# A change to a kernel

A Trainium2 kernel in raw Bass. Each change is traced through the code before it is run; then its result is given, and at the end why.

## The inputs

From the reference program:

~~~python
D_MODEL = 2048
BATCH = 1
SEQ = 512
DEPTH = 1
CHUNK = 64
SSM_WIDTH = D_MODEL // 2
SSM_GROUP = 16
N_SSM_GROUPS = SSM_WIDTH // SSM_GROUP
SSM_STATE = 64
DT_MIN = 1e-3
DT_MAX = 1e-1
HEAD_DIM = 64
N_HEADS = (D_MODEL // 2) // HEAD_DIM
N_KV_HEADS = max(1, N_HEADS // 8)
Q_PER_KV = N_HEADS // N_KV_HEADS
ATTN_WIDTH = N_HEADS * HEAD_DIM
KV_WIDTH = N_KV_HEADS * HEAD_DIM
WINDOW = 128
WINDOW_CHUNKS = WINDOW // CHUNK
KEY_BLOCK = WINDOW_CHUNKS * CHUNK
D_FF = -(-8 * D_MODEL // (3 * 256)) * 256
OFF_U = 0
OFF_Q = OFF_U + SSM_WIDTH
OFF_K = OFF_Q + ATTN_WIDTH
OFF_V = OFF_K + KV_WIDTH
OFF_GA = OFF_V + KV_WIDTH
OFF_GB = OFF_GA + D_MODEL
IN_WIDTH = OFF_GB + D_MODEL
RMS_EPS = 1e-6
NEG_INF = -1e30
kernel_name = 'hybrid_s5_swa_sink_chunk_encoder'
_drawn_inputs = setup_inputs
def setup_inputs(seed: int = 0) -> dict:
    key = jax.random.key(seed)
    ks = jax.random.split(key, 24)
    f32 = jnp.float32
    def nrm(k, shape, scale):
        return jax.random.normal(k, shape, f32) * scale
    nl, g, p, c = DEPTH, N_SSM_GROUPS, SSM_STATE, SSM_GROUP
    n_idx = jnp.arange(p, dtype=f32)
    return {
        'x': nrm(ks[0], (BATCH, SEQ, D_MODEL), 1.0),
        'norm1_g': 1.0 + nrm(ks[1], (nl, D_MODEL), 0.01),
        'w_in': nrm(ks[2], (nl, D_MODEL, IN_WIDTH), D_MODEL ** -0.5),
        'lam_re': -0.5 + nrm(ks[3], (nl, g, p), 0.01),
        'lam_im': math.pi * n_idx + nrm(ks[4], (nl, g, p), 0.01),
        'log_dt': jax.random.uniform(ks[5], (nl, g), f32, math.log(DT_MIN), math.log(DT_MAX)),
        'b_re': nrm(ks[6], (nl, g, p, c), c ** -0.5),
        'b_im': nrm(ks[7], (nl, g, p, c), c ** -0.5),
        'c_re': nrm(ks[8], (nl, g, c, p), p ** -0.5),
        'c_im': nrm(ks[9], (nl, g, c, p), p ** -0.5),
        'd_skip': nrm(ks[10], (nl, g, c), 1.0),
        'w_glu': nrm(ks[11], (nl, SSM_WIDTH, SSM_WIDTH), SSM_WIDTH ** -0.5),
        'b_glu': nrm(ks[12], (nl, SSM_WIDTH), 0.01),
        'sinks': nrm(ks[13], (nl, N_HEADS), 1.0),
        'w_a': nrm(ks[14], (nl, SSM_WIDTH, D_MODEL), SSM_WIDTH ** -0.5),
        'w_b': nrm(ks[15], (nl, ATTN_WIDTH, D_MODEL), ATTN_WIDTH ** -0.5),
        'w_o': nrm(ks[16], (nl, D_MODEL, D_MODEL), D_MODEL ** -0.5),
        'norm2_g': 1.0 + nrm(ks[17], (nl, D_MODEL), 0.01),
        'w_gate': nrm(ks[18], (nl, D_MODEL, D_FF), D_MODEL ** -0.5),
        'w_up': nrm(ks[19], (nl, D_MODEL, D_FF), D_MODEL ** -0.5),
        'w_down': nrm(ks[20], (nl, D_FF, D_MODEL), D_FF ** -0.5),
        'normf_g': 1.0 + nrm(ks[21], (D_MODEL,), 0.01),
    }
def setup_inputs(seed=0):
    import zlib
    import numpy as np
    out = dict(_drawn_inputs(seed))
    spreads = {}
    factors = {'norm1_g': 8.0,
     'lam_re': 64.0,
     'b_re': 2.934,
     'b_im': 2.974,
     'c_re': 2.954,
     'c_im': 2.958,
     'b_glu': 60.434,
     'sinks': 3.484,
     'norm2_g': 31.38,
     'normf_g': 30.548}
    for name, (base, spread) in spreads.items():
        noise = np.random.default_rng([zlib.crc32(name.encode()), seed]).standard_normal(out[name].shape)
        drawn = base * np.exp(spread * noise) if base else spread * noise
        out[name] = __import__('jax').numpy.asarray(drawn.astype(out[name].dtype))
    for name, factor in factors.items():
        out[name] = (out[name] * factor).astype(out[name].dtype)
    return out
~~~

## The kernel

This version passes the check below. Parts that the changes do not touch are left out, as marked.

~~~python
import math
from contextlib import ExitStack
import numpy as np
import concourse.bass as bass
from concourse import mybir
F32 = mybir.dt.float32
F32R = mybir.dt.float32r
ACT = mybir.ActivationFunctionType
ALU = mybir.AluOpType
AX = mybir.AxisListType
P = 128
D = 2048
T = 512
TT = T // P
KT = D // P
HALF = 1024
HT = HALF // P
IN_W = 6400
OFF_Q, OFF_K, OFF_V, OFF_GATE = 1024, 2048, 2176, 2304
DFF = 5632
UNIT = KT * P
NG, GC, NS = 64, 16, 64
L = 8
M = T // L
GP = NG // 2
GB = 8
SCAN = 7
NBLK = GP // GB
# ... lines 29 to 31 left out
KEYS = 128
FB, FT = 4, 11
DK = [4, 4, 3]
NB = D // 512
EPS = 1e-6
# ... lines 37 to 42 left out
U_GATE = 18
U_GLU = 50
U_AB = 54
U_O = 70
U_FF = 86
FB_UNITS = 2 * FT + NB * len(DK)
U_END = U_FF + FB * FB_UNITS
class Chain:
    def __init__(self, eng, sem):
        self.eng, self.sem, self.base, self.n, self.saved = eng, sem, 0, 0, []
    def count(self, ins):
        ins.then_inc(self.sem, 1)
# ... lines 55 to 64 left out
def build(nc, x, norm1_g, w_in, lam_re, lam_im, log_dt, b_re, b_im, c_re, c_im, d_skip, w_glu, b_glu,
# ... lines 66 to 68 left out
    with ctx:
# ... lines 70 to 80 left out
        act_hi = at("act_hi", [P, KT, T], 48, F32R)
        act_lo = at("act_lo", [P, KT, T], 80, F32R)
        ident = at("ident", [P, P], 112)
        vec_t = at("vec_t", [P, 48], 112.5)
        b_half = at("b_half", [P, HT], 112.6875)
        stat = at("stat", [P, 4, TT], 112.71875)
# ... lines 87 to 93 left out
        ssq_p = at("ssq_p", [P, 2, TT], 113)
        a8 = at("a8", [P, 2, 2, GP], 113.5)
        A = 114
        xt = at("xt", [P, TT, D], A)
        x1 = at("x1", [P, TT, D], A)
# ... lines 99 to 140 left out
        zz = at("zz", [P, HT, T], A + 64)
# ... lines 142 to 146 left out
        xn = at("xn", [P, TT, D], A + 32)
# ... lines 148 to 152 left out
        xg = at("xg", [P, TT, D], 48)
        bank = [ctx.enter_context(nc.psum_tensor(f"bank{i}", [P, 512], F32)) for i in range(8)]
# ... lines 155 to 159 left out
        x_here = [sem(f"x_here{t}") for t in range(TT)]
# ... lines 161 to 163 left out
        ssq_ready, var_ready = sem("ssq_ready"), sem("var_ready")
        root_ready, rstd_ready = sem("root_ready"), sem("rstd_ready")
        xa_ready = sem("xa_ready")
        xn_ready = sem("xn_ready")
        tr_done = sem("tr_done")
# ... lines 169 to 187 left out
        y_arg, y_tanh, zz_ready = sem("y_arg"), sem("y_tanh"), sem("zz_ready")
        zhi_ready, zlo_ready = sem("zhi_ready"), sem("zlo_ready")
# ... lines 190 to 194 left out
        xres_here, normf_here = sem("xres_here"), sem("normf_here")
        tok_done = sem("tok_done")
        tok_free = sem("tok_free")
# ... lines 198 to 200 left out
        by_g_ready = sem("by_g_ready")
        out_ready, out_st = sem("out_ready"), sem("out_st")
# ... lines 203 to 206 left out
        x_v = x[0].rearrange("(t p) n -> p t n", p=P)
# ... lines 208 to 210 left out
        def arrived(q, p):
            return 16 * q + 16
# ... lines 213 to 216 left out
        def _(sp):
# ... lines 218 to 221 left out
            for t in range(TT):
                sp.dma_start(xt[:, t, :], x_v[:, t, :]).then_inc(x_here[t], 16)
            def load(u, p, src, dst, first=False):
                if not first:
                    sp.wait_ge(lo_ready, u - 1)
                sp.dma_start(dst, src).then_inc(raw_here[p], 16)
            def load_in(b, first=False):
                cols = [b * P, b * P + NBLK * P, b * (2 * P) + OFF_Q, b * (2 * P) + (OFF_Q + P)]
# ... lines 230 to 261 left out
            with sp.Fori(0, 8) as j:
                for i in range(2):
                    cols = bass.ds(j * (2 * P) + i * P, P)
                    load(U_AB + 2 * j + i, i, wa_v[:, :, cols], slot(raw, i, P)[:, 0:HT])
                    sp.dma_start(slot(raw, i, P)[:, HT:KT], wb_v[:, :, cols]).then_inc(raw_here[i], 16)
# ... lines 267 to 281 left out
            sp.wait_ge(out_st, 16 * TT)
        @block.gpsimd
        def _(pool):
            own = Chain(pool, pool_own)
            pool.wait_ge(x_here[TT - 1], 16)
# ... lines 287 to 327 left out
            v.tensor_tensor(b_sb[:, 1], b_sb[:, 1], t0, ALU.add).then_inc(b_scaled, 1)
# ... lines 329 to 377 left out
            pool.wait_ge(zz_ready, HT)
# ... lines 379 to 383 left out
            with pool.Fori(1, 8) as j:
                for i in range(2):
                    pool.wait_ge(mrg_ready, 2 * j + i - 1)
                    apart(pool)
# ... lines 388 to 394 stand in the diff
            for n in range(NB):
                cols = slice(512 * n, 512 * n + 512)
                for t in range(TT):
                    pool.wait_ge(tok_free, 4 + NB * TT * FB + TT * n + t + 1)
                    pool.tensor_tensor(xg[:, t, cols], x1[:, t, cols], normf[:, cols], ALU.mult
                                       ).then_inc(by_g_ready, 1)
        @block.scalar
        def _(act):
            run = nc.scalar.activation
            def hi(q, p, here, n=UNIT):
                act.wait_ge(raw_here[p], here)
                act.wait_ge(units_done, 2 * q + (p + 1))
# ... lines 407 to 424 stand in the diff
                act.dma_start(vec_raw[r0:r0 + n, :], v.rearrange("(k p) -> k p", p=P)).then_inc(const_here, 16)
            act.dma_start(sink_raw[:, :], sinks[0].partition_broadcast(P)).then_inc(const_here, 16)
            act.wait_ge(dt_here, 48)
            run(dt_r[:, :], dt_r[:, :], ACT.Exp).then_inc(dt_exp, 1)
            act.wait_ge(mag_arg, 1)
            run(lam[:, 2], lam[:, 2], ACT.Exp).then_inc(mag_ready, 1)
            act.wait_ge(ang_ready, 1)
            run(lam[:, 5], lam[:, 4], ACT.Sin, scale=0.5)
# ... lines 433 to 449 stand in the diff
                    if first and i == 0:
                        for e in (2, 3, 0, 1):
                            act.wait_ge(par_t, 2 + (e + 2) % 4)
                            run((b_sb if e < 2 else c_sb)[:, e % 2].rearrange("p g c -> p c g"),
                                bank[2 + e][:, :].rearrange("p (c g) -> p c g", g=GP), ACT.Copy).then_inc(par_out, 1)
                    run(u_p[:, i].rearrange("p s m -> p m s"), bank[i][:, :].rearrange("p (m s) -> p m s", s=L),
                        ACT.Copy).then_inc(read_out, 1)
                step(2)
                run(q_t[:, 2 * b, :], bank[0][:, :], ACT.Copy).then_inc(read_out, 1)
                for e in range(4):
                    act.wait_ge(bint_done, 4 * b + (e + 1))
                    run(bin_t[:, e // 2, 4 * (e % 2):4 * (e % 2) + 4, :],
                        bank[2 + e][:, :].rearrange("p (g w) -> p g w", w=P), ACT.Copy).then_inc(bint_ready, 1)
# ... lines 463 to 467 left out
                for e in range(2):
                    run(k_row[:, 4 * e:4 * e + 4, 7 * GC:], bank[6 + e][0:GP, :].rearrange("p (g w) -> p g w", w=P),
                        ACT.Copy).then_inc(krow_ready, 1)
                step(3)
                run(q_t[:, 2 * b + 1, :], bank[1][:, :], ACT.Copy).then_inc(read_out, 1)
                act.wait_ge(x_done, b + 1)
                for r in range(2):
                    run(state[:, :, r, bass.ds(b * GB, GB)].rearrange("p m g -> p g m"),
                        bank[2 + r][:, :].rearrange("p (g m) -> p g m", m=M), ACT.Copy).then_inc(state_in, 1)
# ... lines 477 to 482 left out
            run(k_pad[0:64, 0, CH:], bank[0][0:64, :], ACT.Copy).then_inc(kv_ev, 1)
            run(k_pad[64:P, 1, CH:], bank[0][64:P, :], ACT.Copy).then_inc(read_out, 1)
# ... lines 485 to 489 left out
            hi(9, 0, arrived(9, 0))
            unit_done(8, 1)
            run(v_t[:, CH:], bank[1][:, :], ACT.Copy).then_inc(read_out, 1)
            def load_y(t):
                h, b = t // NBLK, t % NBLK
                if t == 0:
                    act.wait_ge(y_stored, 16 * L * NBLK)
                elif t >= 2:
                    act.wait_ge(zz_ready, t - 1)
# ... lines 499 to 504 stand in the diff
                    hi(q0 + (i + 1) // 2, (i + 1) % 2, arrived(q0 + (i + 1) // 2, 0))
                    if z is not None:
                        if z + i == 0:
                            load_y(0)
# ... lines 509 to 514 stand in the diff
                    act.wait_ge(read_out, 4 * n + (U_GATE + i + 3))
                    act.dma_start(gate_s[4 * n + i], gate_o[:, i % 2, :]).then_inc(gate_st[i % 2], 16)
                    if z is not None:
                        act.wait_ge(y_arg, z + i + 1)
                        run(g_v[:, i % 2, :], g_v[:, i % 2, :], ACT.Tanh, scale=GELU_C).then_inc(y_tanh, 1)
                gate(0)
                act.wait_ge(scores_done, n + 1)
                run(v_c[:, :], bank[6][:, 0:P], ACT.Copy).then_inc(vc_ready, 1)
                act.wait_ge(neg_ready, n + 1)
                for j in range(PAIRS):
                    run(prob[:, j, :], score[:, j, :], ACT.Exp, bias=neg_max[:, j:j + 1], accum_out=den[:, j:j + 1])
                run(sink_e[:, :], sink_e[:, :], ACT.Exp).then_inc(exps, 1)
# ... lines 527 to 542 left out
            def y_part(b, h):
                act.wait_ge(y_done, 2 * b + (h + 1))
                run(y_sb[:, h], bank[7][:, :].rearrange("p (g m) -> p g m", m=M), ACT.Copy).then_inc(y_ev, 1)
            gates(0, first=True)
            with act.Fori(1, CH_Y) as n:
                gates(n)
            with act.Fori(CH_Y, CH_Z) as n:
# ... lines 550 to 558 stand in the diff
                run(yb_hi[:, 4 * e:4 * e + 4, :], q_t[:, 4 * e:4 * e + 4, :], ACT.Copy).then_inc(ybhi_ready, 1)
            for i in range(2):
                act.wait_ge(gate_st[i], 16 * 16)
            for i in range(4):
                u = U_GLU + i
                if i > 0:
                    hi((u + 1) // 2, (u + 1) % 2, arrived((u + 1) // 2, 0) + (16 if u + 1 == U_AB else 0))
# ... lines 566 to 572 left out
                for e in range(2):
                    n = 2 * i + e
                    act.wait_ge(glu_m, n + 1)
                    run(ya_hi[:, n, :], g_v[:, e, :], ACT.Copy, scale=0.25).then_inc(yahi_ready, 1)
            def merge(j, last=False):
                q = U_AB // 2 + j
                for i in range(2):
                    if i == 0:
                        hi(q, 1, 32 * j + (arrived(U_AB // 2, 1) + 16))
                    elif last:
                        hi(q + 1, 0, arrived(q + 1, 0) + 128)
                    else:
                        hi(q + 1, 0, 32 * j + (arrived(U_AB // 2, 0) + 48))
                    act.wait_ge(mrg_ready, 2 * j + (i + 1))
                    run(act_hi[:, 2 * j + i, :], mrg[:, i, :], ACT.Copy, scale=0.5).then_inc(mhi_ready, 1)
            with act.Fori(0, 7) as j:
                merge(j)
# ... lines 590 to 615 stand in the diff
                            q = q0 + FT + 3 * n + (u + 1) // 2
# ... lines 617 to 644 stand in the diff
        def _(dve):
            v = nc.vector
            own = Chain(dve, dve_own)
            def lo(u, p, n=UNIT):
# ... lines 649 to 666 stand in the diff
                v.tensor_scalar(lam[:, 3, h], lam[:, 1, h], dt_r[:, h:h + 1], None, ALU.mult)
            for h in range(2):
                ins = v.tensor_scalar(lam[:, 2, h], lam[:, 0, h], dt_r[:, h:h + 1], None, ALU.mult)
            ins.then_inc(mag_arg, 1)
            dve.wait_ge(mag_arg, 1)
            own(v.tensor_scalar(lam[:, 4], lam[:, 3], 1.0 / (2.0 * math.pi), ROUND, ALU.mult, ALU.add))
            own(v.tensor_scalar(lam[:, 7], lam[:, 4], -ROUND, None, ALU.add))
            for part in TWO_PI:
                own(v.scalar_tensor_tensor(lam[:, 3], lam[:, 7], -part, lam[:, 3], ALU.mult, ALU.add))
# ... lines 676 to 682 left out
            own(v.tensor_scalar(lam[:, 3], lam[:, 8], -1.0, None, ALU.add))
            own(v.tensor_tensor(lam[:, 4], lam[:, 0], lam[:, 0], ALU.mult))
            own(v.tensor_tensor(lam[:, 5], lam[:, 1], lam[:, 1], ALU.mult))
            own(v.tensor_tensor(lam[:, 4], lam[:, 4], lam[:, 5], ALU.add))
            own(v.reciprocal(lam[:, 12], lam[:, 4]))
            for out_, (i0, i1), (i2, i3), op in ((10, (3, 0), (9, 1), ALU.add), (11, (9, 0), (3, 1), ALU.subtract)):
# ... lines 689 to 691 left out
                ins = v.tensor_tensor(lam[:, out_], lam[:, 7], lam[:, 12], ALU.mult)
                if out_ == 10:
                    own(ins)
# ... lines 695 to 707 stand in the diff
            dve.wait_ge(const_here, 80)
# ... lines 709 to 715 stand in the diff
                    return tile[:, r, bass.ds(b * GB, GB), :]
                def pw(r, l0, n):
                    return powers[:, l0:l0 + n, r, bass.ds(b * GB, GB)].rearrange("p l g -> p g l")
                def product(out_, a, ar, pr, n, l0):
# ... lines 720 to 726 stand in the diff
                else:
                    dve.wait_ge(k_done, b)
                    dve.wait_ge(tab_stored, 48 * b)
# ... lines 730 to 733 left out
                own(v.tensor_tensor(cout[:, 0], cout[:, 0], ct, ALU.subtract))
                own(product(ct, c_sb, 1, 0, L + 1, 0))
                own(product(cout[:, 1], c_sb, 0, 1, L + 1, 0))
                v.scalar_tensor_tensor(cout[:, 1].rearrange("p g l c -> p (g l c)"),
                                       cout[:, 1].rearrange("p g l c -> p (g l c)"), -1.0, tmp[:, :],
                                       ALU.mult, ALU.subtract).then_inc(tab_c, 1)
# ... lines 740 to 753 left out
                v.tensor_tensor(b_in[:, 1], b_in[:, 1], bt, ALU.add).then_inc(tab_b, 1)
# ... lines 755 to 770 left out
            def gelu_arg(t):
                i = t % 2
                dve.wait_ge(yin_here[i], 32 * (t // 2 + 1))
                own(v.scalar_tensor_tensor(y_in[:, i, :], u_in[:, i, :], vec_t[:, 32 + t:33 + t], y_in[:, i, :],
                                           ALU.mult, ALU.add))
                own(v.tensor_tensor(g_v[:, i, :], y_in[:, i, :], y_in[:, i, :], ALU.mult))
                own(v.tensor_scalar(g_v[:, i, :], g_v[:, i, :], 0.044715, 1.0, ALU.mult, ALU.add))
                v.tensor_tensor(g_v[:, i, :], g_v[:, i, :], y_in[:, i, :], ALU.mult).then_inc(y_arg, 1)
            def gelu(t):
                i = t % 2
                dve.wait_ge(y_tanh, t + 1)
                v.scalar_tensor_tensor(zz[:, t, :].rearrange("p (m t) -> p t m", t=L),
# ... lines 783 to 788 stand in the diff
                    lo(u0 + i + 1, (i + 1) % 2)
                    if z is not None:
                        if i > 0:
# ... lines 792 to 798 left out
                for e in range(2):
                    own(v.tensor_tensor(score[:, 4 * e:4 * e + 4, :],
                                        bank[2 + e][:, :].rearrange("p (j w) -> p j w", w=KEYS),
                                        bias[:, 4 * e:4 * e + 4, :], ALU.add))
                if first:
# ... lines 804 to 806 left out
                own(v.tensor_tensor(sink_e[:, :], sink[:, :], row_max[:, :], ALU.subtract))
# ... lines 808 to 810 left out
                own(v.tensor_tensor(den[:, :], den[:, :], sink_e[:, :], ALU.add))
                own(v.reciprocal(den[:, :], den[:, :]))
                v.tensor_tensor(prob[:, :, :], prob[:, :, :], den[:, :].unsqueeze(2).to_broadcast([P, PAIRS, KEYS]),
# ... lines 814 to 819 stand in the diff
                if z is not None:
                    gelu(z + 3)
            attend(0, True)
            with dve.Fori(1, CH_Z) as n:
                own.enter(n - 1, 7)
                attend(n)
# ... lines 826 to 835 stand in the diff
                part = slice(4 * e, 4 * e + 4)
                v.tensor_tensor(yb_lo[:, part, :], q_t[:, part, :], yb_hi[:, part, :].bitcast(F32), ALU.subtract
                                ).then_inc(yblo_ready, 1)
            for i in range(2):
                dve.wait_ge(gate_st[i], 16 * 16)
            for i in range(4):
                u = U_GLU + i
                if i > 0:
                    lo(u + 1, (u + 1) % 2)
                for e in range(2):
# ... lines 846 to 850 left out
                    v.scalar_tensor_tensor(g_v[:, e, :], g_v[:, e, :], 1.0, zz[:, n, :], ALU.add, ALU.mult
                                           ).then_inc(glu_m, 1)
                for e in range(2):
                    n = 2 * i + e
# ... lines 855 to 860 stand in the diff
                    u = 2 * j + (U_AB + i)
                    lo(u + 1, (i + 1) % 2)
                    dve.wait_ge(gin_here[i], 32 * j + 32)
                    dve.wait_ge(units_done, u + 3)
                    own(v.scalar_tensor_tensor(mrg[:, i, :], gate_in[:, i, 0, :], 1.0, bank[i][:, :],
                                               ALU.add, ALU.mult))
                    v.scalar_tensor_tensor(gate_in[:, i, 1, :], gate_in[:, i, 1, :], 1.0, bank[2 + i][:, :],
                                           ALU.add, ALU.mult).then_inc(read_out, 1)
                    dve.wait_ge(read_out, u + 3)
                    v.tensor_tensor(mrg[:, i, :], mrg[:, i, :], gate_in[:, i, 1, :], ALU.add).then_inc(mrg_ready, 1)
                    dve.wait_ge(mhi_ready, 2 * j + (i + 1))
                    v.scalar_tensor_tensor(act_lo[:, 2 * j + i, :], mrg[:, i, :], 0.5,
                                           act_hi[:, 2 * j + i, :].bitcast(F32), ALU.mult, ALU.subtract
                                           ).then_inc(mlo_ready, 1)
                own.leave(8, 2)
            def add_tile(t, n, w, done):
                if t < TT - 1:
                    dve.wait_ge(tok_done, 3 * done + (t + 1))
                else:
                    dve.wait_ge(units_done, w)
                cols = bass.ds(n * 512, 512)
                v.tensor_tensor(x1[:, t, cols], x1[:, t, cols], bank[4 + t][:, :], ALU.add).then_inc(tok_free, 1)
# ... lines 883 to 917 stand in the diff
                    lo(2 * j + u0 + 2, 0)
                    dve.wait_ge(units_done, 2 * j + u0 + 4)
                    dve.wait_ge(ff_read, t + 2)
                    v.tensor_tensor(ff_m[:, :], ff_m[:, :], bank[1][:, :], ALU.mult).then_inc(up_read, 1)
                    dve.wait_ge(up_read, t + 2)
                    dve.wait_ge(ffhi_ready, t + 1)
# ... lines 924 to 929 stand in the diff
                            x_ = 3 * i + e
                            if not (very_last and x_ == 5):
                                lo(6 * n + (x_ + 1) + u0 + 2 * FT, (x_ + 1) % 2, DK[2] * 512 if e == 1 else UNIT)
                        c = 2 * n + i
                        w, done = 6 * n + (3 * i + 3 + 2) + u0 + 2 * FT, f * NB + 2 * n + (i + NB)
# ... lines 935 to 941 stand in the diff
                    down(0)
                    down(1, True)
# ... lines 944 to 950 stand in the diff
        def _(pe):
            mm = nc.tensor.matmul
            def three(out_, a_hi, a_lo, b_hi, b_lo, first, last):
                mm(out_, a_hi, b_hi, start=first, stop=False)
                mm(out_, a_hi, b_lo, start=False, stop=False)
                return mm(out_, a_lo, b_hi, start=False, stop=last)
            def unit_here(u):
                pe.wait_ge(lo_ready, u + 1)
            def tile_unit(u, p, out_):
                unit_here(u)
                for k in range(KT):
                    ins = three(out_, slot(w_hi, p, P)[:, k], slot(w_lo, p, P)[:, k], act_hi[:, k], act_lo[:, k],
                                k == 0, k == KT - 1)
                ins.then_inc(units_done, 1)
# ... lines 965 to 988 stand in the diff
            for i in range(4):
                ins = nc.tensor.transpose(bank[0][:, i * GP:(i + 1) * GP],
                                          lam[:, 8 + i].rearrange("g h p -> g (h p)"), ident[0:GP, 0:GP])
            ins.then_inc(par_t, 1)
            pe.wait_ge(const_here, 80)
# ... lines 994 to 1000 stand in the diff
                for c in range(GC):
                    if i < 2:
                        src = par[:, i].rearrange("g h (p c) -> g (h p) c", c=GC)[:, :, c]
                    else:
                        src = par[:, i].rearrange("g a n -> g (a n)")[:, c * P:(c + 1) * P]
                    ins = nc.tensor.transpose(bank[2 + i][:, c * GP:(c + 1) * GP], src, ident[0:GP, 0:GP])
                ins.then_inc(par_t, 1)
            def mixer_inputs(b, first=False):
                for i in range(3):
                    if not (first and i == 0):
                        in_unit(4 * b + i, i % 2)
                pe.wait_ge(tab_b, b + 1)
                for e in range(4):
                    for g in range(4):
                        ins = nc.tensor.transpose(bank[2 + e][:, g * P:(g + 1) * P],
                                                  b_in[:, e // 2, 4 * (e % 2) + g].rearrange("p l c -> p (l c)"),
                                                  ident[:, :])
                    ins.then_inc(bint_done, 1)
                for g in range(GB):
                    for r in range(2):
                        ins = mm(bank[6 + g // 4][0:GP, (g % 4) * P:(g % 4 + 1) * P], bb_pad[:, r, g, :],
                                 cout[:, r, g, 0:L, :].rearrange("p l c -> p (l c)"), start=r == 0, stop=r == 1)
                ins.then_inc(k_done, 1)
# ... lines 1024 to 1026 left out
                for h in range(2):
                    for g in range(GB):
                        for r in range(2):
                            ins = mm(bank[2 + r][64 * h:64 * h + 64, g * M:(g + 1) * M],
                                     bin_t[:, r, g, 64 * h:64 * h + 64], u2[:, GB * h + g, :], start=True, stop=True)
                ins.then_inc(x_done, 1)
# ... lines 1033 to 1037 left out
            def gates(n, y=None):
                u0 = 4 * n + U_GATE
# ... lines 1040 to 1042 left out
                for j in range(PAIRS):
                    for e in range(2):
                        rows = slice(64 * e, 64 * e + 64)
                        ins = mm(bank[2 + j // 4][rows, (j % 4) * KEYS:(j % 4 + 1) * KEYS], q_c[rows, j, :],
                                 k_c[rows, j // 4, :], start=True, stop=True)
                ins.then_inc(scores_done, 1)
# ... lines 1049 to 1053 left out
                for j in range(PAIRS):
                    ins = nc.tensor.transpose(bank[4 + j // 4][:, (j % 4) * P:(j % 4 + 1) * P], prob[:, j, :],
                                              ident[:, :])
                    if j % 4 == 3:
                        ins.then_inc(pt_done, 1)
# ... lines 1059 to 1063 left out
                for kv in range(2):
                    for e in range(2):
                        ins = mm(bank[6][64 * e:64 * e + 64, 256 * kv:256 * kv + 256], v_c[:, 64 * kv:64 * kv + 64],
                                 prob_t[:, 4 * kv:4 * kv + 4, 64 * e:64 * e + 64], start=True, stop=True)
                ins.then_inc(pv_done, 1)
            def y_part(b, h):
# ... lines 1070 to 1075 left out
                for g in range(GB):
# ... lines 1077 to 1079 left out
                    ins = mm(o, cy[rows, 1, g, :], st_c[rows, 1, g, :], start=False, stop=True)
                ins.then_inc(y_done, 1)
# ... lines 1082 to 1087 left out
            for i in range(4):
# ... lines 1089 to 1091 left out
                for k in range(HT):
                    if i == 0:
                        pe.wait_ge(zlo_ready, k + 1)
                    for e in range(2):
                        cols = slice(e * P, (e + 1) * P)
                        ins = three(bank[2 * e + p][:, :], slot(w_hi, p, 256)[:, k, cols],
                                    slot(w_lo, p, 256)[:, k, cols], act_hi[:, k], act_lo[:, k], k == 0, k == HT - 1)
                ins.then_inc(units_done, 1)
            pe.wait_ge(yblo_ready, 2)
            with pe.Fori(0, 8) as j:
                for i in range(2):
# ... lines 1103 to 1105 left out
                    for e, (a_hi, a_lo) in ((1, (yb_hi, yb_lo)), (0, (ya_hi, ya_lo))):
                        if e == 0:
                            pe.wait_ge(yalo_ready, HT)
                        for k in range(HT):
                            ins = three(bank[2 * e + i][:, :], slot(w_hi, i, P)[:, HT * e + k],
                                        slot(w_lo, i, P)[:, HT * e + k], a_hi[:, k], a_lo[:, k], k == 0, k == HT - 1)
                    ins.then_inc(units_done, 1)
            def tok_unit(u, p, kt0, kn, s_hi, s_lo, first, last, w):
                unit_here(u)
                for t in range(TT):
                    if first:
                        pe.wait_ge(tok_free, w + (t + 1))
                    for k in range(kn):
                        toks = slice(t * P, (t + 1) * P)
                        ins = three(bank[4 + t][:, :], s_hi[:, kt0 + k, toks], s_lo[:, kt0 + k, toks],
                                    slot(w_hi, p, 512)[:, k], slot(w_lo, p, 512)[:, k],
                                    first and k == 0, last and k == kn - 1)
                    if t == TT - 1:
                        ins.then_inc(units_done, 1)
                    elif last:
                        ins.then_inc(tok_done, 1)
            with pe.Fori(0, NB) as n:
# ... lines 1128 to 1134 stand in the diff
                if not first:
                    pe.wait_ge(ff_read, f * FT + j + 1)
                    tile_unit(2 * j + u0, 0, bank[0][:, :])
                pe.wait_ge(up_read, f * FT + j + 1)
                tile_unit(2 * j + u0 + 1, 1, bank[1][:, :])
            def ff_down(f):
                u0 = f * FB_UNITS + U_FF
                with pe.Fori(0, 2) as n:
                    for i in range(2):
                        for e in range(3):
                            x_ = 3 * i + e
                            pe.wait_ge(fflo_ready, f * FT + min(4 * e + 4, FT))
# ... lines 1147 to 1163 left out
    return np.ascontiguousarray(b.transpose(1, 2, 0, 3).reshape(P, PAIRS, KEYS), dtype=np.float32)
# ... lines 1165 to 1179 left out
~~~

## The check

Each version is built for the chip and then run in the instruction-level simulator with its race detector on. The run must end, and the outputs must be finite and agree with the reference within bounds. A version can fail by a data race, a semaphore race, a deadlock, NaN or inf, wrong values, a read of memory that it has not written, or a refusal by the build. The simulator fills memory that was never written with NaN and refuses most reads of bytes that still belong to an earlier tile.

## Change 1, to the kernel above

~~~diff
--- before.py
+++ after.py
@@ -388,7 +388,8 @@
                     for e in range(2):
                         pool.dma_start(gate_in[:, i, e, :], gate_s[2 * j + (16 * e + i)]).then_inc(gin_here[i], 16)
             pool.wait_ge(units_done, 2 + U_O)
-            pool.dma_start(x1[:, :, :], x_v).then_inc(xres_here, 16)
+            for t in range(TT):
+                pool.dma_start(x1[:, t, :], x_v[:, t, :]).then_inc(xres_here, 16)
             pool.wait_ge(mlo_ready, KT)
             pool.dma_start(normf[:, :], normf_g.partition_broadcast(P)).then_inc(normf_here, 16)
             pool.wait_ge(normf_here, 16)
@@ -407,18 +408,26 @@
                 run(w_hi[:, p, 0:n], raw[:, p, 0:n], ACT.Copy).then_inc(hi_ready, 1)
             def unit_done(q, p):
                 act.wait_ge(units_done, 2 * q + (p + 3))
-            def square(src, t):
-                run(act_lo[:, 4 * t:4 * t + 4, :].rearrange("p k n -> p (k n)"), src[:, t, :], ACT.Square,
-                    accum_out=stat[:, 0, t:t + 1]).then_inc(ssq_ready, 1)
-            def transposed(c, g0):
+            def square(src, t, cols, scratch, sums):
+                run(scratch, src[:, t, cols], ACT.Square, accum_out=sums[:, t:t + 1]).then_inc(ssq_ready, 1)
+            def early_squares(c, src, scratch):
+                for t in range(TT):
+                    act.wait_ge(tok_free, 4 + NB * TT * (FB if c == 2 else 0) + TT * (NB - 2) + t + 1)
+                    square(src, t, slice(0, D - 512), scratch[:, t, 0:D - 512], ssq_p[:, 0])
+            def norm_tile(c, t, dst, done):
+                act.wait_ge(var_ready, TT * c + t + 1)
+                run(stat[:, 2, t:t + 1], stat[:, 1, t:t + 1], ACT.Sqrt).then_inc(root_ready, 1)
+                act.wait_ge(rstd_ready, TT * c + t + 1)
+                src = x1 if c == 1 else dst
+                run(dst[:, t, HALF:], src[:, t, HALF:], ACT.Copy, scale=stat[:, 3, t:t + 1]).then_inc(done, 1)
+            def transposed(c, g0, q, here):
                 for k in range(KT):
                     act.wait_ge(tr_done, c * KT + k + 1)
                     run(act_hi[:, k, :], bank[1 + k % 7][:, :], ACT.Copy, scale=vec_t[:, g0 + k:g0 + k + 1]
                         ).then_inc(nhi_ready, 1)
-            def roots(c):
-                act.wait_ge(var_ready, c + 1)
-                run(stat[:, 2, :], stat[:, 1, :], ACT.Sqrt).then_inc(root_ready, 1)
-                act.wait_ge(rstd_ready, c + 1)
+                    if k == KT // 2:
+                        hi(q, 1, here)
+            scratch = act_lo[:, :, :].rearrange("p (t k) n -> p t (k n)", t=TT)
             act.dma_start(ident[:, :], ident_c[:, :]).then_inc(ident_here, 16)
             for r0, v, n in ((0, norm1_g[0], KT), (16, norm2_g[0], KT),
                              (32, d_skip[0].rearrange("g c -> (g c)"), HT), (40, b_glu[0], HT)):
@@ -433,17 +442,16 @@
             run(lam[:, 6], lam[:, 4], ACT.Sin).then_inc(sin_ready, 1)
             for t in range(TT):
                 act.wait_ge(x_here[t], 16)
-                square(xt, t)
-            roots(0)
-            for t in (2, 3):
-                run(xt[:, t, HALF:], xt[:, t, HALF:], ACT.Copy, scale=stat[:, 3, t:t + 1]).then_inc(xn_ready, 1)
+                square(xt, t, slice(0, D), scratch[:, t], stat[:, 0])
+                norm_tile(0, t, xt, xn_ready)
             hi(0, 0, arrived(0, 0))
             act.wait_ge(vec_ready, 1)
             run(b_half[:, :], vec_t[:, 40:48], ACT.Copy, scale=0.5).then_inc(read_out, 2)
-            transposed(0, 0)
+            transposed(0, 0, 0, arrived(0, 1))
             def mixer_inputs(b, first):
                 def step(i):
-                    hi(2 * b + (i + 1) // 2, (i + 1) % 2, arrived(2 * b + (i + 1) // 2, 0))
+                    if not (first and i == 0):
+                        hi(2 * b + (i + 1) // 2, (i + 1) % 2, arrived(2 * b + (i + 1) // 2, 0))
                     unit_done(2 * b + i // 2, i % 2)
                 for i in range(2):
                     step(i)
@@ -499,6 +507,10 @@
                 for dst, src in ((y_in, y_s), (u_in, u_s)):
                     act.dma_start(dst[:, t % 2, :], src[b, h * P:(h + 1) * P].rearrange("c t m -> c (t m)")
                                   ).then_inc(yin_here[t % 2], 16)
+            def z_hi(tiles):
+                for n in tiles:
+                    act.wait_ge(zz_ready, n + 1)
+                    run(act_hi[:, n, :], zz[:, n, :], ACT.Copy, scale=0.5).then_inc(zhi_ready, 1)
             def gates(n, first=False, y=None, z=None):
                 q0 = 2 * n + U_GATE // 2
                 def gate(i):
@@ -509,6 +521,8 @@
                         if z + i + 1 < HT:
                             load_y(z + i + 1)
                     unit_done(q0 + i // 2, i % 2)
+                    if z == HT - 4 and i == 3:
+                        z_hi((0, 1))
                     if not (first and i < 2):
                         act.wait_ge(gate_st[i % 2], 32 * n + 16 * (i // 2))
                     run(gate_o[:, i % 2, :], bank[i % 2][:, :], ACT.Tanh, scale=0.5).then_inc(read_out, 1)
@@ -550,9 +564,7 @@
                 gates(n, y=n - CH_Y)
             for n in range(CH_Z, NCH):
                 gates(n, z=4 * (n - CH_Z))
-            for n in range(HT):
-                act.wait_ge(zz_ready, n + 1)
-                run(act_hi[:, n, :], zz[:, n, :], ACT.Copy, scale=0.5).then_inc(zhi_ready, 1)
+            z_hi(range(2, HT))
             hi(U_GLU // 2, 1, arrived(U_GLU // 2, 1))
             act.wait_ge(yb_ready, NCH)
             for e in range(2):
@@ -590,26 +602,34 @@
             merge(7, last=True)
             def here(q):
                 return 16 * q + (16 + 128)
-            with act.Fori(0, NB) as n:
+            def out_block(n, last=False):
                 for i in range(4):
                     q = 2 * n + (U_O + i + 1) // 2
                     hi(q, (i + 1) % 2, here(q))
+                    if last and i == 2:
+                        early_squares(1, x1, xn)
+            with act.Fori(0, NB - 1) as n:
+                out_block(n)
+            out_block(NB - 1, last=True)
             for t in range(TT):
                 act.wait_ge(tok_free, 4 + (NB - 1) * TT + t + 1)
-                square(x1, t)
-            roots(1)
-            for t in (2, 3):
-                run(xn[:, t, :], x1[:, t, :], ACT.Copy, scale=stat[:, 3, t:t + 1]).then_inc(xn_ready, 1)
-            transposed(1, KT)
-            def ff_block(f, last=False):
+                square(x1, t, slice(D - 512, D), xn[:, t, D - 512:], ssq_p[:, 1])
+                norm_tile(1, t, xn, xn_ready)
+            transposed(1, KT, U_FF // 2, here(U_FF // 2))
+            def ff_block(f, first=False, last=False):
                 q0 = f * (FB_UNITS // 2) + U_FF // 2
-                with act.Fori(0, FT) as j:
-                    hi(q0 + j, 1, here(q0 + j))
+                def tiles(j, first=False):
+                    if not first:
+                        hi(q0 + j, 1, here(q0 + j))
                     unit_done(q0 + j, 0)
                     run(ff_t[:, :], bank[0][:, :], ACT.Tanh, scale=0.5).then_inc(ff_tanh, 1)
                     hi(q0 + j + 1, 0, here(q0 + j + 1))
                     act.wait_ge(up_read, f * FT + j + 2)
                     run(m_hi[:, j, :], ff_m[:, :], ACT.Copy, scale=0.5).then_inc(ffhi_ready, 1)
+                if first:
+                    tiles(0, first=True)
+                with act.Fori(1 if first else 0, FT) as j:
+                    tiles(j)
                 def down(n, very_last=False):
                     for u in range(6):
                         if not (very_last and u == 5):
@@ -617,28 +637,21 @@
                             full = u % 3 != 1
                             hi(q, (u + 1) % 2, here(q), UNIT if full else DK[2] * 512)
                         if very_last and u == 2:
-                            for t in range(TT):
-                                act.wait_ge(tok_free, 4 + NB * TT * (FB + 1) - 2 * TT + t + 1)
-                                run(act_lo[:, 4 * t + 4 - 3:4 * t + 4, :].rearrange("p k n -> p (k n)"),
-                                    x1[:, t, 0:D - 512], ACT.Square, accum_out=ssq_p[:, 0, t:t + 1]
-                                    ).then_inc(ssq_ready, 1)
+                            early_squares(2, x1, scratch)
                 if last:
                     down(0)
                     down(1, True)
                 else:
                     with act.Fori(0, 2) as n:
                         down(n)
-            with act.Fori(0, FB - 1) as f:
+            ff_block(0, first=True)
+            with act.Fori(1, FB - 1) as f:
                 ff_block(f)
             ff_block(FB - 1, last=True)
             for t in range(TT):
                 act.wait_ge(tok_free, 4 + NB * TT * (FB + 1) - TT + t + 1)
-                run(act_lo[:, t, :], x1[:, t, D - 512:], ACT.Square, accum_out=ssq_p[:, 1, t:t + 1]
-                    ).then_inc(ssq_ready, 1)
-                act.wait_ge(var_ready, 2 + t + 1)
-                run(stat[:, 2, t:t + 1], stat[:, 1, t:t + 1], ACT.Sqrt).then_inc(root_ready, 1)
-                act.wait_ge(rstd_ready, 2 + t + 1)
-                run(xg[:, t, HALF:], xg[:, t, HALF:], ACT.Copy, scale=stat[:, 3, t:t + 1]).then_inc(out_ready, 1)
+                square(x1, t, slice(D - 512, D), scratch[:, t, D - 512:], ssq_p[:, 1])
+                norm_tile(2, t, xg, out_ready)
                 act.wait_ge(out_ready, 2 * t + 2)
                 act.dma_start(out_v[:, t, :], xg[:, t, :]).then_inc(out_st, 16)
         @block.vector
@@ -649,18 +662,30 @@
                 dve.wait_ge(hi_ready, u + 1)
                 v.tensor_tensor(w_lo[:, p, 0:n], raw[:, p, 0:n], w_hi[:, p, 0:n].bitcast(F32), ALU.subtract
                                 ).then_inc(lo_ready, 1)
-            def transposed(c, g0):
+            def transposed(c, g0, u):
                 for k in range(KT):
                     dve.wait_ge(nhi_ready, c * KT + k + 1)
                     v.scalar_tensor_tensor(act_lo[:, k, :], bank[1 + k % 7][:, :], vec_t[:, g0 + k:g0 + k + 1],
                                            act_hi[:, k, :].bitcast(F32), ALU.mult, ALU.subtract
                                            ).then_inc(nlo_ready, 1)
-            def rstd(c):
-                dve.wait_ge(ssq_ready, TT * (c + 1))
-                v.tensor_scalar(stat[:, 1, :], stat[:, 0, :], 1.0 / D, EPS, ALU.mult, ALU.add).then_inc(var_ready, 1)
-                dve.wait_ge(root_ready, c + 1)
-                v.reciprocal(stat[:, 3, :], stat[:, 2, :]).then_inc(rstd_ready, 1)
-                dve.wait_ge(rstd_ready, c + 1)
+                    if k == KT // 2:
+                        lo(u, 1)
+            def norm_tile(c, t, dst, done):
+                if c == 0:
+                    dve.wait_ge(ssq_ready, t + 1)
+                else:
+                    dve.wait_ge(ssq_ready, TT * 2 * c + t + 1)
+                    own(v.tensor_tensor(stat[:, 0, t:t + 1], ssq_p[:, 0, t:t + 1], ssq_p[:, 1, t:t + 1], ALU.add))
+                v.tensor_scalar(stat[:, 1, t:t + 1], stat[:, 0, t:t + 1], 1.0 / D, EPS, ALU.mult, ALU.add
+                                ).then_inc(var_ready, 1)
+                dve.wait_ge(root_ready, TT * c + t + 1)
+                if c == 2:
+                    dve.wait_ge(by_g_ready, NB * TT - TT + t + 1)
+                v.reciprocal(stat[:, 3, t:t + 1], stat[:, 2, t:t + 1]).then_inc(rstd_ready, 1)
+                dve.wait_ge(rstd_ready, TT * c + t + 1)
+                src = x1 if c == 1 else dst
+                v.tensor_scalar(dst[:, t, 0:HALF], src[:, t, 0:HALF], stat[:, 3, t:t + 1], None, ALU.mult
+                                ).then_inc(done, 1)
             dve.wait_ge(dt_here, 48)
             dve.wait_ge(dt_exp, 1)
             for h in range(2):
@@ -695,13 +720,8 @@
             ins.then_inc(af_ready, 1)
             dve.wait_ge(par_t, 1)
             v.tensor_copy(ab_f[:, :, :], bank[0][:, 0:4 * GP].rearrange("p (k g) -> p k g", g=GP)).then_inc(par_out, 1)
-            rstd(0)
             for t in range(TT):
-                v.tensor_scalar(xt[:, t, 0:HALF], xt[:, t, 0:HALF], stat[:, 3, t:t + 1], None, ALU.mult
-                                ).then_inc(xa_ready, 1)
-            for t in (0, 1):
-                v.tensor_scalar(xt[:, t, HALF:], xt[:, t, HALF:], stat[:, 3, t:t + 1], None, ALU.mult
-                                ).then_inc(xn_ready, 1)
+                norm_tile(0, t, xt, xa_ready)
             lo(0, 0)
             dve.wait_ge(units_done, 2)
             v.tensor_copy(vec_t[:, :], bank[7][:, 0:48]).then_inc(vec_ready, 1)
@@ -709,7 +729,7 @@
             for e in range(2):
                 v.tensor_copy(sink[64 * e:64 * e + 64, :], sink_raw[64 * e:64 * e + 64, e::2])
             dve.wait_ge(vec_ready, 1)
-            transposed(0, 0)
+            transposed(0, 0, 1)
             own(v.memset(bb_pad[:, :, :, :], 0.0))
             def tables(b, first):
                 def blk(tile, r):
@@ -720,7 +740,8 @@
                     shape = [P, GB, n, GC]
                     return v.tensor_tensor(out_, blk(a, ar).unsqueeze(2).to_broadcast(shape),
                                            pw(pr, l0, n).unsqueeze(3).to_broadcast(shape), ALU.mult)
-                lo(4 * b + 1, 1)
+                if not first:
+                    lo(4 * b + 1, 1)
                 if first:
                     dve.wait_ge(par_out, 5)
                     dve.wait_ge(powers_ready, 1)
@@ -783,6 +804,11 @@
                                        g_v[:, i, :].rearrange("p (t m) -> p t m", t=L), 1.0,
                                        y_in[:, i, :].rearrange("p (t m) -> p t m", t=L), ALU.add, ALU.mult
                                        ).then_inc(zz_ready, 1)
+            def z_lo(tiles):
+                for n in tiles:
+                    dve.wait_ge(zhi_ready, n + 1)
+                    v.scalar_tensor_tensor(act_lo[:, n, :], zz[:, n, :], 0.5, act_hi[:, n, :].bitcast(F32),
+                                           ALU.mult, ALU.subtract).then_inc(zlo_ready, 1)
             def attend(n, first=False, z=None):
                 u0 = 4 * n + U_GATE
                 def lo_gelu(i):
@@ -814,6 +840,8 @@
                                 ALU.mult).then_inc(prob_ready, 1)
                 lo_gelu(2)
                 lo_gelu(3)
+                if z == HT - 4:
+                    z_lo((0, 1))
                 dve.wait_ge(pv_done, n + 1)
                 v.tensor_scalar(q_t[:, :, bass.ds(n * CH, CH)], bank[6][:, :].rearrange("p (j w) -> p j w", w=CH),
                                 1.0, None, ALU.mult).then_inc(yb_ready, 1)
@@ -826,10 +854,7 @@
                 own.leave(CH_Z - 1, 7)
             for n in range(CH_Z, NCH):
                 attend(n, z=4 * (n - CH_Z))
-            for n in range(HT):
-                dve.wait_ge(zhi_ready, n + 1)
-                v.scalar_tensor_tensor(act_lo[:, n, :], zz[:, n, :], 0.5, act_hi[:, n, :].bitcast(F32),
-                                       ALU.mult, ALU.subtract).then_inc(zlo_ready, 1)
+            z_lo(range(2, HT))
             lo(U_GLU + 1, 1)
             for e in range(2):
                 dve.wait_ge(ybhi_ready, e + 1)
@@ -855,6 +880,7 @@
                     dve.wait_ge(yahi_ready, n + 1)
                     v.scalar_tensor_tensor(ya_lo[:, n, :], g_v[:, e, :], 0.25, ya_hi[:, n, :].bitcast(F32),
                                            ALU.mult, ALU.subtract).then_inc(yalo_ready, 1)
+            v.memset(stat[:, 2, :], 0.0).then_inc(tok_free, TT)
             with dve.Fori(0, 8) as j:
                 own.enter(j, 2)
                 for i in range(2):
@@ -883,35 +909,27 @@
             def add_up(n, w, done):
                 for t in range(TT):
                     add_tile(t, n, w, done)
-            def last_norm(t):
-                dve.wait_ge(ssq_ready, 2 * TT + TT + t + 1)
-                own(v.tensor_tensor(stat[:, 0, t:t + 1], ssq_p[:, 0, t:t + 1], ssq_p[:, 1, t:t + 1], ALU.add))
-                v.tensor_scalar(stat[:, 1, t:t + 1], stat[:, 0, t:t + 1], 1.0 / D, EPS, ALU.mult, ALU.add
-                                ).then_inc(var_ready, 1)
-                dve.wait_ge(root_ready, 2 + t + 1)
-                dve.wait_ge(by_g_ready, NB * TT - TT + t + 1)
-                v.reciprocal(stat[:, 3, t:t + 1], stat[:, 2, t:t + 1]).then_inc(rstd_ready, 1)
-                dve.wait_ge(rstd_ready, 2 + t + 1)
-                v.tensor_scalar(xg[:, t, 0:HALF], xg[:, t, 0:HALF], stat[:, 3, t:t + 1], None, ALU.mult
-                                ).then_inc(out_ready, 1)
-            v.memset(stat[:, 2, :], 0.0).then_inc(tok_free, 4)
-            dve.wait_ge(xres_here, 16)
-            with dve.Fori(0, NB) as n:
+            dve.wait_ge(xres_here, 16 * TT)
+            def out_split(n):
                 for i in range(4):
                     lo(4 * n + (U_O + i + 1), (i + 1) % 2)
+            with dve.Fori(0, NB - 1) as n:
+                out_split(n)
                 add_up(n, 4 * n + (U_O + 4 + 2), n)
-            dve.wait_ge(tok_free, 4 + NB * TT)
-            rstd(1)
-            for t in (0, 1):
-                v.tensor_scalar(xn[:, t, :], x1[:, t, :], stat[:, 3, t:t + 1], None, ALU.mult).then_inc(xn_ready, 1)
-            transposed(1, KT)
+            n = NB - 1
+            out_split(n)
+            for t in range(TT):
+                add_tile(t, n, 4 * n + U_O + 4 + 2, n)
+                norm_tile(1, t, xn, xa_ready)
+            transposed(1, KT, U_FF + 1)
             v.memset(stat[:, 0, :], 0.0).then_inc(ff_read, 1)
             v.memset(stat[:, 1, :], 0.0).then_inc(up_read, 1)
-            def ff_block(f, last=False):
+            def ff_block(f, first=False, last=False):
                 u0 = f * FB_UNITS + U_FF
-                with dve.Fori(0, FT) as j:
+                def tiles(j, first=False):
                     t = f * FT + j
-                    lo(2 * j + u0 + 1, 1)
+                    if not first:
+                        lo(2 * j + u0 + 1, 1)
                     dve.wait_ge(ff_tanh, t + 1)
                     v.scalar_tensor_tensor(ff_m[:, :], ff_t[:, :], 1.0, bank[0][:, :], ALU.add, ALU.mult
                                            ).then_inc(ff_read, 1)
@@ -924,6 +942,10 @@
                     v.scalar_tensor_tensor(m_lo[:, j, :], ff_m[:, :], 0.5, m_hi[:, j, :].bitcast(F32),
                                            ALU.mult, ALU.subtract).then_inc(fflo_ready, 1)
                     dve.wait_ge(fflo_ready, t + 1)
+                if first:
+                    tiles(0, first=True)
+                with dve.Fori(1 if first else 0, FT) as j:
+                    tiles(j)
                 def down(n, very_last=False):
                     for i in range(2):
                         for e in range(3):
@@ -935,7 +957,7 @@
                         if very_last and i == 1:
                             for t in range(TT):
                                 add_tile(t, c, w, done)
-                                last_norm(t)
+                                norm_tile(2, t, xg, out_ready)
                         else:
                             add_up(c, w, done)
                 if last:
@@ -944,7 +966,8 @@
                 else:
                     with dve.Fori(0, 2) as n:
                         down(n)
-            with dve.Fori(0, FB - 1) as f:
+            ff_block(0, first=True)
+            with dve.Fori(1, FB - 1) as f:
                 ff_block(f)
             ff_block(FB - 1, last=True)
         @block.tensor
@@ -965,24 +988,31 @@
             def in_unit(u, p):
                 pe.wait_ge(read_out, u + 1)
                 tile_unit(u, p, bank[p][:, :])
-            def transposes(src, c, k):
-                for t in range(TT):
-                    ins = nc.tensor.transpose(bank[1 + k % 7][:, t * P:(t + 1) * P], src[:, t, k * P:(k + 1) * P],
-                                              ident[:, :])
-                ins.then_inc(tr_done, 1)
+            def transpose(src, t, k):
+                return nc.tensor.transpose(bank[1 + k % 7][:, t * P:(t + 1) * P], src[:, t, k * P:(k + 1) * P],
+                                           ident[:, :])
             def norm_and_unit(src, c, u):
-                for k in range(7):
-                    transposes(src, c, k)
+                for ks in ((range(7),), (range(3), range(3, 7)))[c]:
+                    if ks[0] == 3:
+                        pe.wait_ge(tok_free, TT + NB * TT)
+                    for t in range(TT):
+                        pe.wait_ge(xa_ready, TT * c + t + 1)
+                        for k in ks:
+                            ins = transpose(src, t, k)
+                            if t == TT - 1:
+                                ins.then_inc(tr_done, 1)
                 for k in range(KT):
                     pe.wait_ge(nlo_ready, c * KT + k + 1)
                     if k == 0:
                         unit_here(u)
                     ins = three(bank[0][:, :], slot(w_hi, 0, P)[:, k], slot(w_lo, 0, P)[:, k], act_hi[:, k],
                                 act_lo[:, k], k == 0, k == KT - 1)
-                    if k == 1 and c == 0:
-                        pe.wait_ge(xn_ready, TT)
+                    if k == 1:
+                        pe.wait_ge(xn_ready, TT * (c + 1))
                     if 1 <= k <= KT - 7:
-                        transposes(src, c, k + 6)
+                        for t in range(TT):
+                            tr = transpose(src, t, k + 6)
+                        tr.then_inc(tr_done, 1)
                 ins.then_inc(units_done, 1)
             pe.wait_ge(ident_here, 16)
             pe.wait_ge(af_ready, 1)
@@ -994,7 +1024,6 @@
             nc.tensor.transpose(bank[7][:, 0:48], vec_raw[:, :], ident[0:48, 0:48]).then_inc(units_done, 2)
             pe.wait_ge(vec_ready, 1)
             pe.wait_ge(par_out, 1)
-            pe.wait_ge(xa_ready, TT)
             norm_and_unit(xt, 0, 0)
             pe.wait_ge(par_here, 96)
             for i in (2, 3, 0, 1):
@@ -1128,7 +1157,6 @@
                 for i in range(4):
                     pe.wait_ge(mlo_ready, 4 * i + 4)
                     tok_unit(4 * n + (U_O + i), i % 2, 4 * i, 4, act_hi, act_lo, i == 0, i == 3, 4 * n)
-            pe.wait_ge(xn_ready, 2 * TT)
             norm_and_unit(xn, 1, U_FF)
             def ff_tiles(f, j, first=False):
                 u0 = f * FB_UNITS + U_FF
~~~

### Trace

1. Hunks in order.
- Pool: the residual load into `x1` becomes four DMAs on `xres_here`.
- ACT helpers: `square`, `early_squares`, `norm_tile`, and `transposed` with a `hi` at k = 8.
- ACT start: per-tile norm on `xt`. The first `step(0)` loses its `hi`.
- ACT gates: `z_hi((0, 1))` moves into the last gates.
- ACT out-projection: `out_block`, with early squares into `xn` and `ssq_p`. The first FF tile is peeled, and the last norm uses the helpers.
- DVE: matching `norm_tile`, `z_lo`, a `lo` inside `transposed`, the `stat[:, 2]` memset moved before the merges, the out loop peeled, and the FF tile peeled.
- PE: transposes for k < 7 run tile by tile on banks 1 to 7, with waits on `xa_ready`, `xn_ready` and `tok_free`.

2. Residual load. Each DMA adds 16 and DVE waits `16 * TT` = 64, which is the total of all four. No partial count is used, so mixed completions cannot satisfy it early. The destination wait `units_done, 2 + U_O` is unchanged.

3. Counts of the norm semaphores.
- `ssq_ready`: c=0 gives 1..4. For c=1 the early squares give 5..8 and the final ones 9..12; DVE waits `TT * 2 * c + t + 1` = 9..12. For c=2 the early ones give 13..16 and the final ones 17..20; DVE waits 17..20.
- `var_ready`, `root_ready` and `rstd_ready` rise one per tile, and the waits `TT * c + t + 1` match.
- `xa_ready` is raised only by DVE, `xn_ready` only by ACT. PE waits 1..4 and 5..8 on the first, 4 and 8 on the second.
- `out_ready` has two producers. For `2 * t + 2`, could DVE's next half stand in for ACT's? DVE's tile t+1 needs ACT's next root, issued after this wait, so it cannot.

4. c=0, possible deadlock. ACT squares tile 0, then waits `var_ready` 1. DVE reaches that after `par_t` 1, from PE, which needs `ident_here` and `af_ready`. The ACT producers of exp, magnitude and sine are issued before the squares. PE takes `vec_ready` before its first `xa_ready` wait, and DVE gives it after all four norm tiles without needing PE's transposes of `xt`. Lines 676 to 682 and 689 to 691 are left out, but the printed chain has no cycle. DVE scales `xt[:, t, 0:HALF]` only after `ssq_ready`, so the square has finished reading. ACT scales its own half after `rstd_ready`, which follows the same square.

5. PE prologue columns. k = 0..6 reads columns 0..895, inside DVE's 0:1024. k = 7 and above come after `xn_ready`. Does `tr_done` keep its order? Increments are attached only at t = 3, in order k = 0..6, after tiles 0..2 filled the other quarters of each bank. The Trainium skill says transposes packed into one bank are fine because nothing accumulates, so interleaving banks does no harm. In the loop, k = 1..9 transposes 7..15; bank 1+(k+6)%7 was last read for k-1, covered by `nlo_ready`.

6. Unit 1 split inside `transposed(0, ...)`. ACT issues `hi(0, 1, 16)` after `nhi_ready` 9, with `units_done` at least 2 already. DVE's `lo(1, 1)` follows `nlo_ready` 9 and waits `hi_ready` 2. PE needs only nlo for k = 8 to proceed, already issued. The removed `hi` in the first `step(0)` and the removed `lo` in the first `tables` match. Unit 2 is next on both sides.

7. `z_hi((0, 1))` overwrites `act_hi[:, 0:2]`, which the gate units read. z = 4 is n = 7, i = 3. Before it `unit_done(q0 + 1, 1)` waits 2*24+1+3 = 52, and unit 49 finishes at 49+1+2 = 52. That is the last reader before U_GLU = 50. `zz_ready` 2 came with z = 0. DVE's `z_lo` then waits `zhi_ready`, hence also the PE reads of `act_lo`. Could DVE block ACT here? Unit 49 needs `lo(49)` from `lo_gelu(2)`, and unit 50's `hi` precedes `z_hi`; both are earlier. The tanh for tile 7 follows `z_hi` and needs only `y_arg` 8, issued before `z_lo`. The omitted PE order at 1049 to 1063 shows no dependence on `yb_ready` in the printed parts.

8. Moved memset. It zeroes `stat[:, 2]`, last read by DVE's c=0 reciprocals. ACT's next writes there come behind `tok_free` waits above 4, so the memset has completed. PE may now use banks 4..7 at tok unit 70, but PE is in order, and the merge units before it use banks 0..3. The attention readers of banks 4..7 precede the GLU handshakes. Total before the adds is still 4.

9. Out-projection. Early squares in block 3 wait 4 + 8 + t + 1 = 13..16, the adds of n = 2, and read columns 0:1536. DVE's n = 3 writes 1536:2048, disjoint. ACT has issued `hi` 83, 84 and 85 by then. Block 2's adds need units up to 81, whose splits are done, so no cycle forms. The scratch is `xn`, at A+32 to A+64, apart from `act_hi`/`act_lo` still read by PE. Its earlier tenants are unseen, but merge units are done, because x1's load waited `units_done` 72 and DVE waited that load before any add.

10. c=1 writes. DVE writes `xn[:, t, 0:HALF]` over early scratch only after `ssq_ready` 9+t. ACT rewrites its half behind `var_ready`. The sum of the two partials goes through `own(...)` before it is read, which the skill's same-engine read-after-write warning requires. `x1` low columns written by DVE are ordered through ACT's `tok_free` wait and back. PE writes banks 1..3 first; DVE read those in merges before its adds. Banks 4..7 wait `tok_free` 20, all 16 adds plus 4. `act_hi` is overwritten only after `tr_done` 17, behind all `xa_ready`, hence all out units.

11. Unit 87. `hi(43, 1)` waits `units_done` 88, unit 85 finished. Its raw load waits `lo_ready` 86, given in `out_split(3)`. The peeled tile skips both `hi` and `lo` for 87, continues with 88, and the loops start at 1. Python integers for f, j and n serve in the same indexing, as `down(1, True)` shows for `bass.ds`. `stat[:, 0]` and `stat[:, 1]` memsets follow `root_ready` 8, so ACT's reads are over.

12. c=2. Early waits are 4+64+8+t+1, equal to the old 4+80-8+t+1. Scratch is `act_lo`, at 80 to 112, clear of `xg` at 48 to 80. Early columns 0:1536 and final 1536:2048 are disjoint. The `by_g_ready` wait still stands ahead of `rstd_ready`, protecting both halves of `xg`.

13. Weighing. No fault appears in counts, aliases or ordering. The riskiest new access is the early overwrite of `act_hi[:, 0:2]` during gates, closed by `unit_done(q0 + i // 2, i % 2)` reaching 52. Next is the early scratch in `xn`, whose address-sharing neighbours are partly unseen. The forecast is a pass.

Verdict before the run: it passes the check (chance of passing: 88 in 100).

### Result

The version passed the check.

## Why change 1 passed

A near version failed with a data race:

~~~text
PsumBankConflict: PSUM bank conflict (core 0): PE WRITE(bank5) and the earlier DVE READ(bank5) both use PSUM bank 5, partitions 0-31, and nothing orders them: the earlier instruction is DVE instruction #467 and engine PE is only synchronized with DVE instructions through #466.
Prior Instruction I-3140 : DVE TensorTensor wait:S[tok_done]>=11 out=[dt.float32@x1_68_set+3584:[[8192, 128], [1, 512]]] in=[dt.float32@x1_68_set+3584:[[8192, 128], [1, 512]], dt.float32@bank5_set:[[512, 128], [1, 512]]] op=AluOpType.add  update:S[tok_free]++1
[cut]
~~~

From that version to this one:

~~~diff
--- before.py
+++ after.py
@@ -993,10 +993,13 @@
                                            ident[:, :])
             def norm_and_unit(src, c, u):
-                for t in range(TT):
-                    pe.wait_ge(xa_ready, TT * c + t + 1)
-                    for k in range(7):
-                        ins = transpose(src, t, k)
-                        if t == TT - 1:
-                            ins.then_inc(tr_done, 1)
+                for ks in ((range(7),), (range(3), range(3, 7)))[c]:
+                    if ks[0] == 3:
+                        pe.wait_ge(tok_free, TT + NB * TT)
+                    for t in range(TT):
+                        pe.wait_ge(xa_ready, TT * c + t + 1)
+                        for k in ks:
+                            ins = transpose(src, t, k)
+                            if t == TT - 1:
+                                ins.then_inc(tr_done, 1)
                 for k in range(KT):
                     pe.wait_ge(nlo_ready, c * KT + k + 1)
~~~

The easiest place to break is the start of `norm_and_unit(xn, 1, U_FF)`. DVE now runs `add_tile(t, n, ...)` and `norm_tile(1, t, xn, xa_ready)` alternately, so `xa_ready` 5 says only that tile 0 is added and scaled. The adds of tiles 1 to 3 still read banks 5 to 7. The removed `pe.wait_ge(xn_ready, 2 * TT)` had kept PE back.

The near version waited for one tile's `xa_ready` and then wrote k = 0 to 6, banks 1 to 7. Its message shows this: the prior add waits `tok_done` 11 = 3*3 + 2, which is tile 1 of block 3, reading bank 5. PE was synchronized only through the DVE instruction before it. Bank 5 is k = 4.

Here `(range(3), range(3, 7))` sends PE first through banks 1 to 3 for all tiles. Banks 4 to 7 follow `pe.wait_ge(tok_free, TT + NB * TT)`, 20 = 4 from the memset plus 16 adds. `xa_ready` 8, taken in the first pass, already lies behind the last add; by the code the split alone would order the pair (not run), and the `tok_free` wait states it directly.

The deciding rule, from the Trainium skill and the message, is that two engines on one PSUM bank and quadrant must be ordered.

On a chip. No chip run of this version is shown, and a pass in the simulator leaves that open.

The trace in hindsight. The forecast was right. Step 10 decided it: banks 1 to 3 first, banks 4 to 7 behind `tok_free` 20. It did not say that `xa_ready` 5 leaves three adds outstanding, and step 13 ranked the `act_hi[:, 0:2]` overwrite as riskiest, but its closing line is the real one. Steps 4, 7 and 9 leaned partly on left-out lines: the DVE start, the PE order in `gates`, and the earlier tenants of `xn`. The pass settles those doubts for the simulator only.

To carry over. When a wait for all tiles becomes a wait per tile, list every PSUM bank the consumer writes after the first tile's signal, and check that the other engine's reads for the later tiles are over in each of those banks.
